# A change to a kernel

A Trainium2 kernel in raw Bass. Each change is traced through the code before it is run; then its result is given, and at the end why.

## The inputs

From the reference program:

~~~python
D_MODEL = 1024
BATCH = 1
SEQ = 256
DEPTH = 2
HEAD_DIM = 64
ROPE_THETA = 10000.0
NORM_EPS = 1e-6
NEG_INF = -1e30
D_FF = 4 * D_MODEL
Q_BLOCK = 128
MAX_POS_OFFSET = 4096
MLA_HEADS = 8
MLA_Q_RANK = 384
MLA_KV_RANK = 256
MLA_NOPE = 64
MLA_ROPE = 32
MLA_V = 64
DIL_CONFIGS = ((128, 1), (512, 4), (2048, 16))
DIL_GROUPS = len(DIL_CONFIGS)
DIL_HEADS = 4
DIFF_HEADS = 4
DIFF_DIM = 64
MOBA_HEADS = 8
MOBA_BLOCK = 256
MOBA_TOPK = 3
MOBA_Q_CHUNK = 32
N_EVEN = (DEPTH + 1) // 2
N_ODD = DEPTH // 2
EVEN_IN = MLA_Q_RANK + MLA_KV_RANK + MLA_ROPE + 3 * DIL_GROUPS * DIL_HEADS * HEAD_DIM
EVEN_OUT = MLA_HEADS * MLA_V + DIL_HEADS * HEAD_DIM
ODD_IN = 3 * DIFF_HEADS * 2 * DIFF_DIM + 3 * MOBA_HEADS * HEAD_DIM
ODD_OUT = DIFF_HEADS * 2 * DIFF_DIM + MOBA_HEADS * HEAD_DIM
DEPTH_2 = 1
GRID_W = 64
CTX_LEN = 256
MIX_WIDTH = D_MODEL // 2
GQA_HEADS = MIX_WIDTH // HEAD_DIM
GQA_KV_HEADS = GQA_HEADS // 4
NA_HEADS = MIX_WIDTH // HEAD_DIM
NA_WIN_ROWS = 8
N_BRANCHES = 4
def setup_inputs(seed=0):
    out = dict(first_inputs(seed))
    for name, value in second_inputs(seed + 1).items():
        if name != "x":
            out[name + "_2"] = value
    return out
def setup_inputs(seed=0):
    import zlib
    import numpy as np
    out = dict(_drawn_inputs(seed))
    spreads = {}
    factors = {'mla_q_lat_norm': 8.0,
     'mla_kv_lat_norm': 5.971,
     'mla_q_norm': 6.568,
     'mla_k_norm': 5.599,
     'dil_q_norm': 8.0,
     'dil_k_norm': 8.0,
     'diff_q_norm': 4.539,
     'diff_k_norm': 8.0,
     'diff_subln': 3.087,
     'moba_q_norm': 8.0,
     'moba_k_norm': 8.0,
     'norm1_g_2': 8.0,
     'q_norm_g_2': 8.0,
     'k_norm_g_2': 8.0,
     'na_rpb_2': 64.0,
     'conv_b_2': 64.0,
     'conv_norm_g_2': 62.477,
     'final_norm_g_2': 8.284,
     'norm2_g_2': 8.0,
     'router_bias_2': 4.167}
    for name, (base, spread) in spreads.items():
        noise = np.random.default_rng([zlib.crc32(name.encode()), seed]).standard_normal(out[name].shape)
        drawn = base * np.exp(spread * noise) if base else spread * noise
        out[name] = __import__('jax').numpy.asarray(drawn.astype(out[name].dtype))
    for name, factor in factors.items():
        out[name] = (out[name] * factor).astype(out[name].dtype)
    return out
~~~

## The kernel

This version passes the check below. Parts that the changes do not touch are left out, as marked.

~~~python
from contextlib import ExitStack
import numpy as np
import concourse.bass as bass
from concourse import mybir
F32 = mybir.dt.float32
I32 = mybir.dt.int32
R32 = mybir.dt.float32r
ALU = mybir.AluOpType
ACT = mybir.ActivationFunctionType
AX = mybir.AxisListType.X
P = 128
D = 1024
SEQ = 256
KT = D // P
TT = SEQ // P
W = 512
FF = 4 * D
HD = 64
EPS = 1e-6
NEG = -1e30
QR, KVR, NOPE, ROPE, MH = 384, 256, 64, 32, 8
QKD = NOPE + ROPE
DIL = ((128, 1), (512, 4), (2048, 16))
DG, DH = 3, 4
E_IN = QR + KVR + ROPE + 3 * DG * DH * HD
E_OUT = MH * HD + DH * HD
O_IN = 6 * 512
NEXP, EFF = 16, 512
GATE0 = 3840
TAPS = 31
PADT = SEQ + TAPS - 1
LAM_INIT = 0.8 - 0.6 * float(np.exp(-0.3))
RING = 4
SLOT = KT * W
NST = 8
TWO_PI = 2.0 * float(np.pi)
PI_LO = 3.1415925
CONSTS = (("ident", 128), ("c0", 128), ("c1", 256), ("d0", 384), ("d1", 768), ("na", 512), ("ax", 128),
          ("invf", 48), ("tri", 16))
DFT = (("CL", 512), ("SL", 512), ("CD", 128), ("SD", 128))
COLS = (("c", 24), ("adab", 144), ("nmix", 16), ("nmlp", 16), ("n1", 8), ("n2", 8), ("qlat", 3), ("kvlat", 2),
        ("subln", 1), ("convw", 124), ("convb", 4), ("convg", 4))
ROWS = (("mlaq", 96), ("mlak", 96), ("dilq", 64), ("dilk", 64), ("diffq", 64), ("diffk", 64), ("mobaq", 64),
        ("mobak", 64), ("gqaq", 64), ("gqak", 64), ("lam", 256), ("rbias", 16))
def offsets(parts):
    at, out = 0, {}
    for name, n in parts:
        out[name] = (at, at + n)
        at += n
    return out, at
def shape_constants():
# ... lines 52 to 69 left out
    out["invf"] = np.tile(np.concatenate([f, f32_])[None], (P, 1))
    out["tri"] = np.tile((np.arange(4)[None, :] < np.arange(4)[:, None]).astype(np.float32).reshape(1, 16), (P, 1))
# ... lines 72 to 79 left out
def weight_stream(t):
    S = []
    def add(name, src, k, n):
        S.append((name, src.rearrange("(k p) n -> p k n", p=P), k, n))
    def mod(l, j):
        w = t["ada_w"][l] if l < 2 else t["w_mod_2"][0]
        add(("mod", l, j), w[:, j * W:(j + 1) * W], KT, W)
    for j in range(4):
        mod(0, j)
    for i in range(6):
        n = min(W, E_IN - i * W)
        add(("ein", i), t["even_w_in"][0][:, i * W:i * W + n], KT, n)
        mod(0, 4 + i)
    mod(0, 10)
    mod(0, 11)
    add(("uq",), t["mla_w_uq"][0].rearrange("r h d -> r (h d)"), 3, 768)
    add(("ukv",), t["mla_w_ukv"][0].rearrange("r h d -> r (h d)"), 2, 1024)
    for n in range(2):
        add(("eout", n), t["even_w_out"][0][:, n * W:(n + 1) * W], 6, W)
    def mlp(l):
        for j in range(FF // W):
            add(("w1", l, j), t["mlp_w1"][l][:, j * W:(j + 1) * W], KT, W)
            for m in mod_in_mlp(j):
                mod(l + 1, m)
            add(("w2", l, j), t["mlp_w2"][l][j * W:(j + 1) * W, :], 4, D)
    mlp(0)
    for i in range(6):
        add(("oin", i), t["odd_w_in"][0][:, i * W:(i + 1) * W], KT, W)
    for n in range(2):
        add(("oout", n), t["odd_w_out"][0][:, n * W:(n + 1) * W], KT, W)
    mlp(1)
    for i, (a, n) in enumerate(IN2):
        add(("in2", i), t["w_in_2"][0][:, a:a + n], KT, n)
    for b in range(4):
        add(("gate", 2 * b), t["w_in_2"][0][:, GATE0 + 2 * b * W:GATE0 + (2 * b + 1) * W], KT, W)
        add(("branch", b), t["w_branch_2"][0, b], 4, D)
        add(("gate", 2 * b + 1), t["w_in_2"][0][:, GATE0 + (2 * b + 1) * W:GATE0 + (2 * b + 2) * W], KT, W)
    for n in range(2):
        add(("out2", n), t["w_out_2"][0][:, n * W:(n + 1) * W], KT, W)
    return S
def mod_in_mlp(j):
    return (j,) if j < 4 else (2 * j - 4, 2 * j - 3)
IN2 = ((0, 512), (512, 256), (768, 512), (1280, 512), (1792, 512), (2304, 512), (2816, 512), (3328, 512))
CTX_AT = {1: 0, 3: 256, 4: 768}
MODSEQ = [(0, j) for j in range(12)] + [(1, j) for j in range(12)]
for _j in range(12):
    MODSEQ += [(2, _j)] + ([(3, _j)] if _j < 4 else [])
def spread(ap, dim, n):
    ap = ap.unsqueeze(dim)
    shape = list(ap.shape)
    shape[dim] = n
    return ap.broadcast_to(shape)
def units():
    out = []
    for ph, heads in (("dil", DH), ("mla", MH), ("diff", 4), ("moba", 8), ("gqa", 8), ("na", 8)):
        out += [(ph, h, t) for h in range(heads) for t in range(TT)]
    return out
def program(nc, t, out):
    stream = weight_stream(t)
    number = {s[0]: n for n, s in enumerate(stream)}
    NSTREAM = len(stream)
    CO, NCO = offsets(CONSTS)
    CC, NCC = offsets(COLS)
    CR, NCR = offsets(ROWS)
    UNITS = units()
    ctx = ExitStack()
    with ctx:
        def sb(name, n, dt=F32):
            return ctx.enter_context(nc.sbuf_tensor(name, [P, n], dt))
        sems = {}
        def S(name):
            if name not in sems:
                sems[name] = ctx.enter_context(nc.semaphore(name))
            return sems[name]
# ... lines 154 to 157 left out
        X = sb("X", TT * D)[:, :].rearrange("p (t n) -> p t n", t=TT)
# ... lines 159 to 161 left out
        U = sb("U", 6144)
        AUX = sb("AUX", 4608)
        QK = sb("QK", 4608)
        def at(name, first, n):
            return nc.alloc_sbuf_tensor_at(name, [P, n], R32, offset=arena + 4 * first)
        WH = at("WH", 0, 4096)[:, :].rearrange("p (s n) -> p s n", s=4)
        WL = at("WL", 4096, 4096)[:, :].rearrange("p (s n) -> p s n", s=4)
        HH = at("HH", 8192, 1024)[:, :].rearrange("p (k n) -> p k n", k=4)
        HL = at("HL", 9216, 1024)[:, :].rearrange("p (k n) -> p k n", k=4)
        XH = at("XH", 10240, 2048)[:, :].rearrange("p (k n) -> p k n", k=KT)
        XL = at("XL", 12288, 2048)[:, :].rearrange("p (k n) -> p k n", k=KT)
        OTb = sb("OT", KT * SEQ)
        OT = OTb[:, :].rearrange("p (k n) -> p k n", k=KT)
        G = sb("G", 4 * D)[:, :].rearrange("p (s n) -> p s n", s=4)
# ... lines 176 to 178 left out
        acc = scratch[:, 0:2 * W].rearrange("p (s n) -> p s n", s=2)
        tmp = scratch[:, 2 * W:4 * W].rearrange("p (s n) -> p s n", s=2)
        nab = scratch[:, :].rearrange("p (s t n) -> p s t n", s=2, t=2)
        ones = sb("ones", P)
        zero = sb("zero", 1)
        cond = sb("cond", 24)
# ... lines 185 to 198 left out
        ps = ctx.enter_context(nc.psum_tensor("ps", [P, 8, W], F32))
        DF, NDFT = offsets(DFT)
# ... lines 201 to 224 left out
        YF = AUX[:, 0:1024].rearrange("p (k n) -> p k n", k=4)
        Z = YF
        YC = AUX[:, 1024:2048].rearrange("p (k n) -> p k n", k=4)
# ... lines 228 to 231 left out
        def chunk(name):
            n = number[name]
            _, _, k, w = stream[n]
            s = n % RING
            return ring[:, s * SLOT:s * SLOT + k * w].rearrange("p (k n) -> p k n", k=k)
        def arrived(eng, name):
            n = number[name]
            eng.wait_ge(S(f"loaded{n % RING}"), 16 * (n // RING + 1))
            return chunk(name)
# ... lines 241 to 257 left out
        def last_in(s):
            return stream[max(range(s, NSTREAM, RING))][0]
        def quarter(w, i):
            return w[:, :, i * P:(i + 1) * P] if w.shape[1] == KT else w[:, i:i + 1, :]
        def split_slot(cu, k):
            return [w[:, cu % 4, :].rearrange("p (k n) -> p k n", k=k) for w in (WH, WL)]
        def expert_unit(e, j, i):
            c, q = (i % 2, i // 2) if i < 8 else (2, i - 8)
            m = 3 * j + c
            s, k = m % RING, KT if c < 2 else 4
            w = ring[:, s * SLOT:(s + 1) * SLOT].rearrange("p (k n) -> p k n", k=k)
            return s, 16 * (loads_of[s] + m // RING + 1) + e * 12, quarter(w, q), KT if c < 2 else 1
        def qkt(off, tiles):
            return QK[:, off:off + tiles * SEQ].rearrange("p (k n) -> p k n", k=tiles)
        mlaQ, mlaK = qkt(0, 8), qkt(2048, 8)
        dilQ, dilK = qkt(0, 6), qkt(1536, 6)
        diffQ, diffK, mobaQ, mobaK = qkt(0, 4), qkt(1024, 4), qkt(2048, 4), qkt(3072, 4)
        gqaQ, gqaK, gqaC = qkt(0, 4), qkt(1024, 1), qkt(1280, 1)
        naQ, naK, naC = qkt(1536, 4), qkt(2560, 4), qkt(3584, 4)
        def half(ap, h, a, n):
            return ap[64 * (h % 2):64 * (h % 2) + 64, h // 2, a:a + n]
        def scores_of(u):
# ... lines 280 to 296 left out
        def softmax_of(u):
            ph, h, t = u
            nk = P * (t + 1)
            if ph == "dil":
                return [(0, DG * nk, con(f"d{t}"))]
            if ph == "diff":
                return [(m * nk, nk, con(f"c{t}")) for m in range(2)]
            if ph in ("mla", "moba"):
                return [(0, nk, con(f"c{t}"))]
            if ph == "gqa":
                return [(0, 2 * SEQ, zero[:, :].broadcast_to([P, W]))]
            return [(0, 2 * SEQ, nab[:, h % 2, t, :])]
# ... lines 309 to 326 left out
        def blocks_of(u):
            return sum(len(v) for _, v in values_of(u))
# ... lines 329 to 331 left out
        def output_of(u):
            ph, h, t = u
            if ph == "diff":
                return OkO[:, t, h * P:(h + 1) * P]
            ok = {"mla": OkE, "dil": OkE, "moba": OkO, "gqa": OkB, "na": OkB}[ph]
            c = (0 if ph in ("mla", "gqa") else 512) + h * HD
            return ok[:, t, c:c + HD]
        def wide(u):
            return u[0] == "dil"
        def pt_bank(i):
            b = 4 if wide(UNITS[i]) else 4 + i % 2
            return ps[:, b:b + 2, :].rearrange("p b n -> p (b n)") if wide(UNITS[i]) else ps[:, b, :]
        def s_bank(i):
            return ps[:, 2 * (i % 2):2 * (i % 2) + 2, :].rearrange("p b n -> p (b n)")
        def span(ph):
            ids = [i for i, u in enumerate(UNITS) if u[0] == ph]
            return ids[0], ids[-1] + 1
# ... lines 349 to 373 left out
        TRPH = ("dil", "mla", "otE", "odd", "otO", "b2", "otB")
        tr0 = {}
        at = 0
        for ph in TRPH:
# ... lines 378 to 404 left out
        HPH = ("dilq", "dilk", "mla", "odd0", "odd1", "odd3", "odd4", "gq", "gk")
        hc0 = {}
        at = 0
        for ph in HPH:
            hc0[ph] = at
            at += len(head_calls(ph))
        def calls_until(ph):
            return hc0[ph] + len(head_calls(ph))
# ... lines 413 to 428 left out
        for ph in ("ein", "lat", "oin", "in2"):
            g0[ph] = at
            at += len(groups(ph))
        def small_loads():
            return [(X, t["x"][0].rearrange("(t p) n -> p t n", p=P)), (consts[:, :], t["consts"]), (cols[:, :], t["cols"]),
                    (rows[:, :], t["rows"].partition_broadcast(P)), (posi[:, :], t["positions"]),
                    (wrt[:, :].rearrange("p (k n) -> p k n", k=KT), t["w_router_2"].rearrange("(k p) n -> p k n", p=P))]
        NSMALL = len(small_loads())
        RES = ("eout", "mlp0", "oout", "mlp1", "out2")
        NORMS = ("mix0", "mlp0", "mix1", "mlp1", "mix2", "ctx2", "mlp2")
# ... lines 439 to 467 left out
        def _(pe):
            mm = nc.tensor.matmul
            pe.wait_ge(S("consts_in"), 16 * NSMALL)
            pe.wait_ge(S("ones_set"), 2)
            def mm3(o, lh, ll, rh, rl, start, stop):
                mm(o, lh, rh, start=start, stop=False)
                mm(o, lh, rl, start=False, stop=False)
                return mm(o, ll, rh, start=False, stop=stop)
            def mod_sum(q):
                pe.wait_ge(S("mod_acc"), q + 1)
                if q:
                    pe.wait_ge(S("mod_fin"), q)
                mm(ps[:, 6, :], ones[:, :], acc[:, q % 2, :], start=True, stop=True).then_inc(S("mod_sum"), 1)
            def norm_transposes(i):
                pe.wait_ge(S("norm_scaled"), 2 * (i + 1))
                for k in range(KT):
                    n = KT * i + k
                    if n >= 4 and k % 2 == 0:
                        pe.wait_ge(S("norm_out"), n - 2)
                    for tt in range(TT):
                        last = nc.tensor.transpose(ps[:, 4 + (k // 2) % 2, 256 * (k % 2) + P * tt:256 * (k % 2) + P * tt + P],
                                                   xs[:, tt, k * P:(k + 1) * P], ident)
                    last.then_inc(S("norm_tr"), 1)
# ... lines 491 to 503 left out
            def head_transposes(ph, j0=0, j1=None):
                for j, (src, dst) in list(enumerate(tr_list(ph)))[j0:j1]:
                    n = tr0[ph] + j
                    if n >= 4 and n % 2 == 0:
                        pe.wait_ge(S("qkt_out"), n - 2)
                    for tt in range(TT):
                        s = src(tt)
                        d = s.shape[-1]
                        last = nc.tensor.transpose(ps[0:d, 4 + (n // 2) % 2, 256 * (n % 2) + P * tt:256 * (n % 2) + P * tt + P],
                                                   s, ident)
                    last.then_inc(S("qkt"), 1)
            def attention(ph):
                a, b = span(ph)
                def score(i):
                    if i >= 2:
                        pe.wait_ge(S("masked"), i - 1)
                    for c, q, k, n in scores_of(UNITS[i]):
                        last = mm(s_bank(i)[:, c:c + n], q, k, start=True, stop=True)
                    last.then_inc(S("scored"), 1)
                def transposes(i):
                    pe.wait_ge(S("exped"), i + 1)
                    lag = 1 if wide(UNITS[i]) else 2
                    if i >= lag:
                        pe.wait_ge(S("pt_out"), i - lag + 1)
                    for j in range(blocks_of(UNITS[i])):
                        last = nc.tensor.transpose(pt_bank(i)[:, j * P:(j + 1) * P], Eb[:, i % 3, j * P:(j + 1) * P], ident)
                    last.then_inc(S("pt"), 1)
                def weigh(i):
                    pe.wait_ge(S("pt_out"), i + 1)
                    if i >= 2:
                        pe.wait_ge(S("o_out"), i - 1)
                    n = 0
                    for (c0, c1), vs in values_of(UNITS[i]):
                        for j, v in enumerate(vs):
                            last = mm(ps[:, 6 + i % 2, c0:c1], PTb[:, i % 2, n * P:(n + 1) * P], v,
                                      start=(j == 0), stop=(j == len(vs) - 1))
                            n += 1
                    last.then_inc(S("weighed"), 1)
                for i in range(a, b + 3):
                    if i < b:
                        score(i)
                    if a <= i - 2 < b:
                        transposes(i - 2)
                    if a <= i - 3:
                        weigh(i - 3)
            def out_projection(name, nk, r):
                for n in range(2):
                    wt = arrived(pe, (name, n))
                    for tt in range(TT):
                        for k in range(nk):
                            last = mm(ps[:, 2 * n + tt, :], (M2 if name == "out2" else OT)[:, k, P * tt:P * tt + P],
                                      wt[:, k, :], start=(k == 0), stop=(k == nk - 1))
                        last.then_inc(S("res"), 1)
            def mlp(l, q0, r):
                qd = [q0]
                for j in range(FF // W):
                    for f in range(4):
                        cu, n = 64 * l + 8 * j + f, 32 * l + 4 * j + f
                        wh, wl = split_slot(cu, KT)
                        pe.wait_ge(S("lo_done"), cu + 1)
                        if n >= 2:
                            pe.wait_ge(S("hid_read"), 3 * (n - 1))
                        for k in range(KT):
                            last = mm3(ps[:, 4 + n % 2, 0:SEQ], wh[:, k, :], wl[:, k, :], XH[:, k, :], XL[:, k, :],
                                       start=(k == 0), stop=(k == KT - 1))
                        last.then_inc(S("hid"), 1)
                    for k in range(4):
                        cu = 64 * l + 8 * j + 4 + k
                        wh, wl = split_slot(cu, 1)
                        pe.wait_ge(S("lo_done"), cu + 1)
                        pe.wait_ge(S("hid_out"), 32 * l + 4 * j + k + 1)
                        for n in range(2):
                            for tt in range(TT):
                                c, cn = slice(P * tt, P * tt + P), slice(n * W, (n + 1) * W)
                                last = mm3(ps[:, 2 * n + tt, :], HH[:, k, c], HL[:, k, c], wh[:, 0, cn], wl[:, 0, cn],
                                           start=(j == 0 and k == 0), stop=(j == 7 and k == 3))
                                if j == 7 and k == 3:
                                    last.then_inc(S("res"), 1)
                        if not (j == 7 and k == 3):
                            last.then_inc(S("w2_used"), 1)
                    for m in mod_in_mlp(j):
                        mod_sum(qd[0])
                        qd[0] += 1
                        if l == 1 and m < 4:
                            mod_sum(qd[0])
                            qd[0] += 1
            for q in range(4):
                mod_sum(q)
            norm_transposes(0)
            pe.wait_ge(S("norm_out"), KT)
            projections("ein", after=lambda name: mod_sum(4 + name[1]) if name[0] == "ein" else None)
            pe.wait_ge(S("lat_scaled"), 1)
            for k in range(5):
# ... lines 597 to 607 left out
            head_transposes("dil")
            pe.wait_ge(S("qkt_out"), tr0["mla"])
            pe.wait_ge(S("proj_out"), g0["oin"])
            pe.wait_ge(S("mod_fin"), 12)
            attention("dil")
            pe.wait_ge(S("roped"), calls_until("mla"))
            head_transposes("mla")
            pe.wait_ge(S("qkt_out"), tr0["otE"])
            attention("mla")
            pe.wait_ge(S("o_out"), span("mla")[1])
            head_transposes("otE")
            pe.wait_ge(S("qkt_out"), tr0["odd"])
            out_projection("eout", 6, 0)
            norm_transposes(1)
            pe.wait_ge(S("split_x"), 1)
            mlp(0, 12, 1)
            norm_transposes(2)
            pe.wait_ge(S("norm_out"), 3 * KT)
            def after_odd(name):
                if name[1] == 4:
                    pe.wait_ge(S("roped"), calls_until("odd1"))
                    head_transposes("odd", 0, 8)
            projections("oin", after_odd)
            pe.wait_ge(S("qkt_out"), tr0["odd"] + 8)
            pe.wait_ge(S("proj_out"), g0["in2"])
            attention("diff")
            pe.wait_ge(S("roped"), calls_until("odd4"))
            head_transposes("odd", 8, 16)
            pe.wait_ge(S("qkt_out"), tr0["otO"])
            attention("moba")
            pe.wait_ge(S("sub_done"), 1)
            pe.wait_ge(S("o_out"), span("moba")[1])
            head_transposes("otO")
            pe.wait_ge(S("qkt_out"), tr0["b2"])
            out_projection("oout", 8, 2)
            norm_transposes(3)
            pe.wait_ge(S("split_x"), 2)
            mlp(1, 24, 3)
            norm_transposes(4)
            norm_transposes(5)
            pe.wait_ge(S("norm_out"), 6 * KT)
            def after_b2(name):
                if name[1] == 3:
                    pe.wait_ge(S("roped"), calls_until("gk"))
                    head_transposes("b2", 0, 6)
                if name[1] == 5:
                    head_transposes("b2", 6, None)
# ... lines 655 to 673 left out
            CL = dft("CL").rearrange("p (t n) -> p t n", t=2)
            SL = dft("SL").rearrange("p (t n) -> p t n", t=2)
# ... lines 676 to 681 left out
            for g in range(4):
                pe.wait_ge(S("dft1_out"), g + 1)
                b, c = 4 + g // 2, SEQ * (g % 2)
                mm(ps[:, b, c:c + SEQ], dft("CD"), Z12[:, g, 0:SEQ], start=True, stop=False)
                mm(ps[:, b, c:c + SEQ], dft("SD"), Z12[:, g, SEQ:2 * SEQ], start=False, stop=True).then_inc(S("dft2"), 1)
            pe.wait_ge(S("dft2_out"), 4)
            pe.wait_ge(S("conv_sq"), 1)
# ... lines 689 to 755 left out
        def _(act):
            A = nc.scalar.activation
            for dst, src in small_loads():
                act.dma_start(dst, src).then_inc(S("consts_in"), 16)
            act.wait_ge(S("consts_in"), 16 * NSMALL)
            A(cond[:, :], col("c"), ACT.Silu).then_inc(S("cond"), 1)
            act.wait_ge(S("angles"), 2)
            A(rope[:, 0:192], rope[:, 0:192], ACT.Sin).then_inc(S("sines"), 1)
            A(lam[:, 2:4], lam[:, 0:2], ACT.Exp).then_inc(S("lam_exp"), 1)
            def square_sums(i, src):
                for tt in range(TT):
                    A(xs[:, tt, :], src[:, tt, :], ACT.Square, accum_out=ss[:, 2 * (i % 2) + tt:2 * (i % 2) + tt + 1]) \
                        .then_inc(S("norm_sq"), 1)
            def norm_out(i, dst):
                l, v = ((0, 0), (0, 3), (1, 0), (1, 3), (2, 0), (3, 0), (2, 3))[i]
                act.wait_ge(S("coef"), i + 1)
                for k in range(KT):
                    act.wait_ge(S("norm_tr"), KT * i + (k | 1) + 1)
                    p = ps[:, 4 + (k // 2) % 2, 256 * (k % 2):256 * (k % 2) + 256]
                    ins = A(dst[:, k, :], p, ACT.Identity, bias=modc[:, l, v, k:k + 1], scale=coef[:, i, k:k + 1])
                    if i in (1, 3, 6):
                        ins = A(XH[:, k, :], p, ACT.Identity, bias=modc[:, l, v, k:k + 1], scale=coef[:, i, k:k + 1])
                    ins.then_inc(S("norm_out"), 1)
            def proj_out(ph, place, only=None):
                for j, (name, _, nk, tt, c, w) in enumerate(groups(ph)):
                    if only is not None and name[1] not in only:
                        continue
                    g = g0[ph] + j
                    act.wait_ge(S("proj"), g + 1)
                    cps = place(j, name, tt, c, w, ps[:, g % 4, 0:w])
                    for dst, src, *scale in cps:
                        last = A(dst, src, ACT.Copy, scale=scale[0] if scale else 1.0)
                    last.then_inc(S("proj_out"), 1)
            def qkt_out(ph, j0=0, j1=None):
                for j, (src, dst) in list(enumerate(tr_list(ph)))[j0:j1]:
                    n = tr0[ph] + j
                    act.wait_ge(S("qkt"), (n | 1) + 1)
                    d = dst.shape[0]
                    gain = col("subln")[:, 0:1] if ph == "otO" and j < 4 else 1.0
                    A(dst, ps[0:d, 4 + (n // 2) % 2, 256 * (n % 2):256 * (n % 2) + 256], ACT.Copy, scale=gain) \
                        .then_inc(S("qkt_out"), 1)
            def head_squares(ph, projected):
                act.wait_ge(S("proj_out"), projected)
                for n, (x, *_) in enumerate(head_calls(ph)):
                    c = hc0[ph] + n
                    if c >= 2:
                        act.wait_ge(S("heads_summed"), c - 1)
                    h, d = x.shape[1], x.shape[2]
                    A(sqb[:, c % 2, 0:h * d].rearrange("p (h d) -> p h d", h=h), x, ACT.Square).then_inc(S("heads_sq"), 1)
            def attention(ph):
                a, b = span(ph)
                for i in range(a, b + 2):
                    if i < b:
                        act.wait_ge(S("masked"), i + 1)
                        for j, (c, n, _) in enumerate(softmax_of(UNITS[i])):
                            last = A(Eb[:, i % 3, c:c + n], Eb[:, i % 3, c:c + n], ACT.Exp, bias=mx[:, i % NST, j:j + 1],
                                     scale=-1.0, accum_out=sm[:, i % NST, j:j + 1])
                        last.then_inc(S("exped"), 1)
                    if i - 2 >= a:
                        m = i - 2
                        n = P * blocks_of(UNITS[m])
                        act.wait_ge(S("pt"), m + 1)
                        if m >= 2:
                            act.wait_ge(S("weighed"), m - 1)
                        A(PTb[:, m % 2, 0:n], pt_bank(m)[:, 0:n], ACT.Copy).then_inc(S("pt_out"), 1)
            def mlp_hi(l, u):
                j, i = u // 8, u % 8
                cu = 64 * l + u
                w = arrived(act, ("w1", l, j) if i < 4 else ("w2", l, j))
                if u >= 4:
                    if i < 4:
                        act.wait_ge(S("w2_used"), 31 * l + 4 * (j - 1) + i + 1)
                    else:
                        act.wait_ge(S("hid"), 32 * l + 4 * j + i - 4 + 1)
                A(split_slot(cu, KT if i < 4 else 1)[0], quarter(w, i % 4), ACT.Copy).then_inc(S("hi_done"), 1)
            def mlp(l):
                for n in range(32):
                    m = 32 * l + n
                    act.wait_ge(S("hid"), m + 1)
                    if m >= 2:
                        act.wait_ge(S("hid_out"), m - 1)
                    r, sq = tmp[:, m % 2, 0:SEQ], tmp[:, m % 2, SEQ:2 * SEQ]
                    A(r, ps[:, 4 + m % 2, 0:SEQ], ACT.Relu).then_inc(S("hid_read"), 1)
                    act.wait_ge(S("hid_read"), 3 * m + 1)
                    A(HH[:, n % 4, :], r, ACT.Square).then_inc(S("hid_read"), 1)
                    A(sq, r, ACT.Square).then_inc(S("hid_read"), 1)
                    mlp_hi(l, 8 * (n // 4) + 4 + n % 4)
                    if n % 4 == 3 and n < 31:
                        for f in range(4):
                            mlp_hi(l, 8 * (n // 4 + 1) + f)
# ... lines 846 to 859 left out
            for k in range(5):
                act.wait_ge(S("lat_tr"), min((k | 1) + 1, 5))
                gain = col("qlat")[:, k:k + 1] if k < 3 else col("kvlat")[:, k - 3:k - 2]
                A(cT[:, k, :], ps[:, 4 + (k // 2) % 2, 256 * (k % 2):256 * (k % 2) + 256], ACT.Copy, scale=gain) \
                    .then_inc(S("lat_out"), 1)
            def lat_place(j, name, tt, c, w, p):
                if name[0] == "uq":
                    return [(AUX[:, 768 * tt + c:768 * tt + c + w], p)]
                h0 = c // P
                v = p.rearrange("p (h d) -> p h d", d=P)
                return [(Km[:, tt, h0:h0 + 4, 0:NOPE], v[:, :, 0:NOPE]), (Vm[:, tt, h0:h0 + 4, :], v[:, :, NOPE:])]
# ... lines 871 to 910 left out
            def in2_place(j, name, tt, c, w, p):
                i = name[1]
                seen = [g for g in groups("in2")[:j] if g[0] == name]
                if len(seen) >= 2:
                    return [(Uc[:, tt, CTX_AT[i]:CTX_AT[i] + w], p)]
                dst = U2[:, tt, IN2[i][0]:IN2[i][0] + w]
                if i == 0:
                    return [(dst.rearrange("p (j g d) -> p g j d", g=2, d=HD), p.rearrange("p (g j d) -> p g j d", g=2, d=HD))]
                return [(dst, p, HD ** -0.5) if i == 2 else (dst, p)]
# ... lines 920 to 953 left out
            def expert_hi(e, j, i):
                s, load, w, k = expert_unit(e, j, i)
                act.wait_ge(S(f"loaded{s}"), load)
                if i < 3:
                    act.wait_ge(S("w2_used"), 62 + 3 * j - 2 + i + e * 3)
                elif i == 3:
                    act.wait_ge(S("res"), 20 + 4 * j + e * 4)
                elif i % 2 == 0:
                    act.wait_ge(S("gate_used"), 4 * j + (i - 4) // 2 + 1 + e * 4)
                else:
                    act.wait_ge(S("merge"), 32 + 4 * j + (i - 4) // 2 + 1 + e * 4)
                A(split_slot(i, k)[0], w, ACT.Copy).then_inc(S("hi_done"), 1)
# ... lines 966 to 970 left out
            def expert(e, j, last=False):
                def silu(f):
                    act.wait_ge(S("merge"), 32 + 4 * j + f + 1 + e * 4)
                    act.wait_ge(S("merge_out"), 32 + 4 * j + f - 1 + e * 4)
                    A(tmp[:, f % 2, 0:SEQ], ps[:, 4 + f % 2, 0:SEQ], ACT.Silu).then_inc(S("merge_act"), 1)
                for f in range(4):
                    expert_hi(e, j, 4 + 2 * f)
                    expert_hi(e, j, 5 + 2 * f)
                    silu(f)
                if not last:
                    for i in range(4):
                        expert_hi(e, j + 1, i)
# ... lines 983 to 990 left out
        def _(pool):
            pool.memset(ones[:, :], 1.0).then_inc(S("ones_set"), 1)
            pool.memset(zero[:, :], 0.0).then_inc(S("ones_set"), 1)
            pool.wait_ge(S("consts_in"), 16 * NSMALL)
            def gate_bias(l):
                for i, v in enumerate((2, 5)):
                    b = (t["ada_b"][l] if l < 2 else t["b_mod_2"][0])[v * D:(v + 1) * D]
                    pool.dma_start(G[:, 2 * (l % 2) + i, :], b.partition_broadcast(P)) \
                        .then_inc(S(f"gate_bias{l}"), 16)
            links = [0]
            def link(ins):
                links[0] += 1
                ins.then_inc(S("pool_chain"), 1)
                pool.wait_ge(S("pool_chain"), links[0])
            def rotate(ph):
                for n, (x, _, _, cos, sin, r0, pairs) in enumerate(head_calls(ph)):
# ... lines 1007 to 1027 left out
                    pool.wait_ge(S("roped"), hc0[ph] + n + 1)
            def mlp(l):
                for j in range(FF // W):
                    for i in range(8):
                        cu = 64 * l + 8 * j + i
                        hi, lo = split_slot(cu, KT if i < 4 else 1)
                        src = quarter(chunk(("w1", l, j) if i < 4 else ("w2", l, j)), i % 4)
                        pool.wait_ge(S("hi_done"), cu + 1)
                        pool.tensor_tensor(out=lo, in0=src, in1=hi.bitcast(F32), op=ALU.subtract).then_inc(S("lo_done"), 1)
            def expert(e, j):
                for i in range(12):
                    _, _, src, k = expert_unit(e, j, i)
                    hi, lo = split_slot(i, k)
                    pool.wait_ge(S("hi_done"), 128 + 12 * j + i + 1 + e * 12)
                    pool.tensor_tensor(out=lo, in0=src, in1=hi.bitcast(F32), op=ALU.subtract).then_inc(S("lo_done"), 1)
            def na_bias(h):
                if h >= 2:
                    pool.wait_ge(S("masked"), span("na")[0] + 2 * (h - 1))
                pool.dma_start(nab[:, h % 2, :, 0:256], t["na_bias"][h].rearrange("(t p) n -> p t n", p=P)) \
                    .then_inc(S("nab_in"), 16)
            def na_mask(h):
                pool.wait_ge(S("nab_in"), 16 * (h + 1))
                pool.tensor_tensor(out=nab[:, h % 2, :, 0:256], in0=nab[:, h % 2, :, 0:256],
                                   in1=con("na").rearrange("p (t n) -> p t n", t=2), op=ALU.add).then_inc(S("nab"), 1)
# ... lines 1052 to 1080 left out
        def _(dve):
            V = nc.vector
            chain = [0]
            def link(ins):
                chain[0] += 1
                ins.then_inc(S("dve_chain"), 1)
                dve.wait_ge(S("dve_chain"), chain[0])
            def ts(o, i, a, b=None, p=ALU.mult, q=ALU.add):
                if b is None:
                    return V.tensor_scalar(o, i, a, None, p)
                return V.tensor_scalar(o, i, a, b, p, q)
            def tt_(o, a, b, op=ALU.mult):
                return V.tensor_tensor(o, a, b, op)
            def stt(o, a, s, b, p=ALU.mult, q=ALU.add):
                return V.scalar_tensor_tensor(out=o, in0=a, scalar=s, in1=b, op0=p, op1=q)
            def rstd(y, x, inv_n, scale=None):
                n = x.shape[-1]
                v, xh = (wn[:, i, 0:n] for i in range(2))
                link(ts(v, x, inv_n, EPS))
                ts(xh, v, -0.5)
                link(ts(y.bitcast(I32), v.bitcast(I32), -0.5, 1597463007.0))
                for _ in range(3):
                    link(tt_(v, y, y))
                    link(tt_(v, v, xh))
                    link(stt(y, v, 1.5, y, ALU.add, ALU.mult))
                if scale is not None:
                    link(ts(y, y, scale))
            def norm_heads(ph):
                for n, (x, gain, scale, *_) in enumerate(head_calls(ph)):
                    c = hc0[ph] + n
                    h, d = x.shape[1], x.shape[2]
                    dve.wait_ge(S("heads_sq"), c + 1)
                    V.reduce_sum(ss[:, 16:16 + h], sqb[:, c % 2, 0:h * d].rearrange("p (h d) -> p h d", h=h), axis=AX) \
                        .then_inc(S("heads_summed"), 1)
                    dve.wait_ge(S("heads_summed"), c + 1)
                    rstd(wn[:, 2, 0:h], ss[:, 16:16 + h], 1.0 / d, scale)
                    link(tt_(x, x, spread(wn[:, 2, 0:h], 2, d)))
                    tt_(x, x, spread(gain, 1, h)).then_inc(S("heads_scaled"), 1)
            def mod_acc(q):
                l, j = MODSEQ[q]
                name = ("mod", min(l, 2), j)
                w = arrived(dve, name)
                a = acc[:, q % 2, :]
                c0 = 8 * min(l, 3) if l > 1 else 0
                c0 = {0: 0, 1: 0, 2: 8, 3: 16}[l]
                link(ts(a, w[:, 0, :], cond[:, c0:c0 + 1]))
                for k in range(1, KT):
                    ins = stt(a, w[:, k, :], cond[:, c0 + k:c0 + k + 1], a)
                    if k < KT - 1:
                        link(ins)
                ins.then_inc(S("mod_acc"), 1)
            def mod_fin(q):
                l, j = MODSEQ[q]
                v, hf = j // 2, j % 2
                dve.wait_ge(S("mod_sum"), q + 1)
                p = ps[:, 6, :]
                if v in (2, 5):
                    dve.wait_ge(S(f"gate_bias{l}"), 32)
                    g = G[:, 2 * (l % 2) + v // 3, hf * W:(hf + 1) * W]
                    tt_(g, g, p, ALU.add).then_inc(S("mod_fin"), 1)
                    dve.wait_ge(S("mod_fin"), q + 1)
                    return
                w4 = mtmp.rearrange("p (c n) -> p c n", c=4)
                link(tt_(w4, p.rearrange("p (c n) -> p c n", c=4), spread(ident, 1, 4)))
                m = modc[:, l, v, 4 * hf:4 * hf + 4]
                link(V.reduce_sum(m, w4, axis=AX))
                bias = col("adab")[:, 48 * min(l, 2) + 8 * v + 4 * hf:48 * min(l, 2) + 8 * v + 4 * hf + 4]
                tt_(m, m, bias, ALU.add).then_inc(S("mod_fin"), 1)
                dve.wait_ge(S("mod_fin"), q + 1)
            def norm(i, src):
                l, v = ((0, 1), (0, 4), (1, 1), (1, 4), (2, 1), (3, 1), (2, 4))[i]
                gain = (col("nmix")[:, 0:8], col("nmlp")[:, 0:8], col("nmix")[:, 8:16], col("nmlp")[:, 8:16],
                        col("n1"), col("n1"), col("n2"))[i]
                stt(coef[:, i, :], modc[:, l, v, :], 1.0, gain, ALU.add, ALU.mult).then_inc(S("coef"), 1)
                dve.wait_ge(S("norm_sq"), 2 * i + 2)
                r = ss[:, 4:6]
                rstd(r, ss[:, 2 * (i % 2):2 * (i % 2) + 2], 1.0 / D)
                for tt in range(TT):
                    ts(xs[:, tt, :], src[:, tt, :], r[:, tt:tt + 1]).then_inc(S("norm_scaled"), 1)
            def split_x(i, n):
                for k in range(KT):
                    dve.wait_ge(S("norm_out"), KT * i + k + 1)
                    last = tt_(XL[:, k, :], hT[:, k, :], XH[:, k, :].bitcast(F32), ALU.subtract)
                last.then_inc(S("split_x"), 1)
            def mlp_lo(l, j):
                for f in range(4):
                    n = 32 * l + 4 * j + f
                    dve.wait_ge(S("hid_read"), 3 * n + 3)
                    tt_(HL[:, f, :], tmp[:, n % 2, SEQ:2 * SEQ], HH[:, f, :].bitcast(F32), ALU.subtract) \
                        .then_inc(S("hid_out"), 1)
            def mlp(l, q):
                q0 = q
                for j in range(FF // W):
                    mlp_lo(l, j)
                    for m in mod_in_mlp(j):
                        for _ in range(2 if l == 1 and m < 4 else 1):
                            mod_acc(q)
                            if q > q0:
                                mod_fin(q - 1)
                            q += 1
                mod_fin(q - 1)
            def residual(r, s):
                for n in range(2):
                    for tt in range(TT):
                        m = 2 * n + tt
                        dve.wait_ge(S("res"), 4 * r + m + 1)
                        link(tt_(xs[:, tt, n * W:(n + 1) * W], ps[:, m, :], G[:, s, n * W:(n + 1) * W]))
                        x = X[:, tt, n * W:(n + 1) * W]
                        tt_(x, x, xs[:, tt, n * W:(n + 1) * W], ALU.add).then_inc(S("res_out"), 1)
                dve.wait_ge(S("res_out"), 4 * r + 4)
            def attention(ph, between=None):
                a, b = span(ph)
                for i in range(a, b + 4):
                    if i < b:
                        dve.wait_ge(S("scored"), i + 1)
                        if i >= 3:
                            dve.wait_ge(S("pt"), i - 2)
                        if ph == "na" and i % 2 == 0:
                            dve.wait_ge(S("nab"), (i - a) // 2 + 1)
                        for j, (c, n, mask) in enumerate(softmax_of(UNITS[i])):
                            pc = j * W
                            last = V.tensor_tensor_reduce(out=Eb[:, i % 3, c:c + n], in0=s_bank(i)[:, pc:pc + n], in1=mask[:, 0:n],
                                                          scale=-1.0, scalar=3e38, op0=ALU.add, op1=ALU.min,
                                                          accum_out=mx[:, i % NST, j:j + 1])
                        last.then_inc(S("masked"), 1)
                    if a <= i - 4:
                        m = i - 4
                        dve.wait_ge(S("weighed"), m + 1)
                        o = ps[:, 6 + m % 2, :]
                        n = 2 if ph == "diff" else 1
                        link(V.reciprocal(rc[:, m % NST, 0:n], sm[:, m % NST, 0:n]))
                        if ph == "diff":
                            t2 = wn[:, 2, 0:P]
                            link(stt(t2, o[:, P:2 * P], rc[:, m % NST, 1:2], spread(lam[:, 5], 1, P), ALU.mult, ALU.mult))
                            stt(output_of(UNITS[m]), o[:, 0:P], rc[:, m % NST, 0:1], t2).then_inc(S("o_out"), 1)
                        else:
                            ts(output_of(UNITS[m]), o[:, 0:HD], rc[:, m % NST, 0:1]).then_inc(S("o_out"), 1)
                    if between:
                        between(i)
            def sub_norm():
                dve.wait_ge(S("o_out"), span("diff")[1])
                sq = hTb[:, 0:1024].rearrange("p (t h d) -> p t h d", t=2, h=4)
                o = OkO[:, :, 0:512].rearrange("p t (h d) -> p t h d", h=4)
                for tt in range(TT):
                    last = tt_(sq[:, tt], o[:, tt], o[:, tt])
                link(last)
                link(V.reduce_sum(ss[:, 16:24], hTb[:, 0:1024].rearrange("p (g d) -> p g d", d=P), axis=AX))
                rstd(wn[:, 2, 0:8], ss[:, 16:24], 1.0 / P, 1.0 - LAM_INIT)
                for tt in range(TT):
                    last = tt_(o[:, tt], o[:, tt], spread(wn[:, 2, 4 * tt:4 * tt + 4], 2, P))
                last.then_inc(S("sub_done"), 1)
            cw = col("convw").rearrange("p (c j) -> p c j", c=4)
            TAP_ORDER = [TAPS // 2] + [j for j in range(TAPS) if j != TAPS // 2]
# ... lines 1234 to 1265 left out
            link(tt_(tm, tm, sn, ALU.max))
            ts(cs, tm, -1.0, float(np.pi / 2)).then_inc(S("angles"), 1)
            lv = row("lam").rearrange("p (i d) -> p i d", i=4)
            for i in range(2):
                link(V.tensor_tensor_reduce(out=rw[:, 3, 0:64], in0=lv[:, 2 * i, :], in1=lv[:, 2 * i + 1, :], scale=1.0,
                                            scalar=0.0, op0=ALU.mult, op1=ALU.add, accum_out=lam[:, i:i + 1]))
            V.engine_nop().then_inc(S("angles"), 1)
            dve.wait_ge(S("cond"), 1)
            for q in range(4):
                mod_acc(q)
# ... lines 1276 to 1299 left out
            for q in (7, 8):
                mod_acc(q)
                mod_fin(q - 1)
            norm_heads("dilk")
            for q in (9, 10, 11):
                mod_acc(q)
                mod_fin(q - 1)
            mod_fin(11)
            norm_heads("mla")
            attention("dil")
            attention("mla")
            residual(0, 0)
            norm(1, X)
            split_x(1, 0)
            mlp(0, 12)
            residual(1, 1)
            norm(2, X)
            for c in (0, 1, 3, 4):
                norm_heads(f"odd{c}")
            attention("diff")
            attention("moba", between=lambda i: sub_norm() if i == span("moba")[0] + 4 else None)
            residual(2, 2)
            norm(3, X)
            split_x(3, 1)
            mlp(1, 24)
            residual(3, 3)
            norm(4, X)
            dve.wait_ge(S("ctx_in"), 16)
            dve.wait_ge(S("norm_tr"), 5 * KT)
            norm(5, ctx_x)
            norm_heads("gq")
            norm_heads("gk")
            for f in range(4):
                dve.wait_ge(S("glu_sig"), f + 1)
# ... lines 1334 to 1367 left out
            tri = con("tri").rearrange("p (a b) -> p a b", a=4)
            def ranks(dst, v, n, w1, w2):
                for g in range(n):
                    a = spread(v[:, g, :], 1, 4)
                    b = spread(v[:, g, :], 2, 4)
                    tt_(w1[:, g], a, b, ALU.is_gt)
                    last = tt_(w2[:, g], a, b, ALU.is_equal)
                link(last)
                link(tt_(w2, w2, spread(tri, 1, n)))
                link(tt_(w1, w1, w2, ALU.add))
                link(V.reduce_sum(dst, w1, axis=AX))
# ... lines 1379 to 1396 left out
            with dve.Fori(0, NEXP // 4) as it:
                e = it * 4
                for j in range(4):
# ... lines 1400 to 1407 left out
                    for n in range(2):
                        for tt in range(TT):
# ... lines 1410 to 1413 left out
                            y = accY[:, tt, n * W:(n + 1) * W]
                            stt(y, ps[:, m, :], gt[:, bass.ds(16 * tt + e + j, 1)], y).then_inc(S("res_out"), 1)
            dve.wait_ge(S("res_out"), 20 + 4 * NEXP)
            for tt in range(TT):
# ... lines 1418 to 1423 left out
            for tt in range(TT):
                stt(xs[:, tt, :], X[:, tt, :], ss[:, 4 + tt:5 + tt], G[:, 2, :], ALU.mult, ALU.mult).then_inc(S("final_done"), 1)
def kernel(**inputs):
    import concourse.bacc as _bacc
# ... lines 1428 to 1430 left out
    def col(v):
        return v.reshape(-1, P).T
# ... lines 1433 to 1452 left out
    aps = {n: nc.dram_tensor("in_" + n, v.shape, mybir.dt.from_np(v.dtype), kind="ExternalInput").ap() for n, v in arr.items()}
    out = nc.dram_tensor("out_0", (1, SEQ, D), F32, kind="ExternalOutput").ap()
# ... lines 1455 to 1458 left out
~~~

## The check

Each version is built for the chip and then run in the instruction-level simulator with its race detector on. The run must end, and the outputs must be finite and agree with the reference within bounds. A version can fail by a data race, a semaphore race, a deadlock, NaN or inf, wrong values, a read of memory that it has not written, or a refusal by the build. The simulator fills memory that was never written with NaN and refuses most reads of bytes that still belong to an earlier tile. The race detector takes semaphore waits and drains, with what follows from them, as order. Queue order serves between TensorE's matmuls and transposes, except in the row-tile case below; on another engine it does not order a compute instruction's write after an earlier compute instruction's read, whatever the distance. It also counts as data races, when nothing orders them, two engines on one PSUM bank and 32-partition quadrant, reads included; two matmuls from different row tiles of one tiling mode into one bank and quadrant; and two Pool instructions in which different Q7 cores both read or both write the same 16 partitions, the cores being counted from each operand's start partition. A wait on an engine's compute instruction covers its earlier compute instructions. Most reads of SBUF or PSUM bytes last written under another tensor's name are refused, padding included.

## Change 1, to the kernel above

~~~diff
--- before.py
+++ after.py
@@ -94,17 +94,21 @@
     mod(0, 11)
     add(("uq",), t["mla_w_uq"][0].rearrange("r h d -> r (h d)"), 3, 768)
     add(("ukv",), t["mla_w_ukv"][0].rearrange("r h d -> r (h d)"), 2, 1024)
+    for j in MOD_IN_ATT["mla"][0][1]:
+        mod(1, j)
     for n in range(2):
         add(("eout", n), t["even_w_out"][0][:, n * W:(n + 1) * W], 6, W)
     def mlp(l):
         for j in range(FF // W):
             add(("w1", l, j), t["mlp_w1"][l][:, j * W:(j + 1) * W], KT, W)
-            for m in mod_in_mlp(j):
+            add(("w2", l, j), t["mlp_w2"][l][j * W:(j + 1) * W, :], 4, D)
+            for m in mod_in_mlp(l, j):
                 mod(l + 1, m)
-            add(("w2", l, j), t["mlp_w2"][l][j * W:(j + 1) * W, :], 4, D)
     mlp(0)
     for i in range(6):
         add(("oin", i), t["odd_w_in"][0][:, i * W:(i + 1) * W], KT, W)
+    for j in MOD_IN_ATT["moba"][0][1]:
+        mod(2, j)
     for n in range(2):
         add(("oout", n), t["odd_w_out"][0][:, n * W:(n + 1) * W], KT, W)
     mlp(1)
@@ -117,8 +121,11 @@
     for n in range(2):
         add(("out2", n), t["w_out_2"][0][:, n * W:(n + 1) * W], KT, W)
     return S
-def mod_in_mlp(j):
-    return (j,) if j < 4 else (2 * j - 4, 2 * j - 3)
+def mod_in_mlp(l, j):
+    if l == 0:
+        return (4 + j,)
+    return (2 + j,) if j < 6 else (2 * j - 4, 2 * j - 3)
+MOD_IN_ATT = {"mla": ((1, (0, 1, 2, 3)), 12, 4), "moba": ((2, (0, 1)), 24, 4)}
 IN2 = ((0, 512), (512, 256), (768, 512), (1280, 512), (1792, 512), (2304, 512), (2816, 512), (3328, 512))
 CTX_AT = {1: 0, 3: 256, 4: 768}
 MODSEQ = [(0, j) for j in range(12)] + [(1, j) for j in range(12)]
@@ -267,6 +274,8 @@
             s, k = m % RING, KT if c < 2 else 4
             w = ring[:, s * SLOT:(s + 1) * SLOT].rearrange("p (k n) -> p k n", k=k)
             return s, 16 * (loads_of[s] + m // RING + 1) + e * 12, quarter(w, q), KT if c < 2 else 1
+        def mod_bank(q):
+            return 1 if any(q0 <= q < q0 + n for _, q0, n in MOD_IN_ATT.values()) else 6
         def qkt(off, tiles):
             return QK[:, off:off + tiles * SEQ].rearrange("p (k n) -> p k n", k=tiles)
         mlaQ, mlaK = qkt(0, 8), qkt(2048, 8)
@@ -477,7 +486,7 @@
                 pe.wait_ge(S("mod_acc"), q + 1)
                 if q:
                     pe.wait_ge(S("mod_fin"), q)
-                mm(ps[:, 6, :], ones[:, :], acc[:, q % 2, :], start=True, stop=True).then_inc(S("mod_sum"), 1)
+                mm(ps[:, mod_bank(q), :], ones[:, :], acc[:, q % 2, :], start=True, stop=True).then_inc(S("mod_sum"), 1)
             def norm_transposes(i):
                 pe.wait_ge(S("norm_scaled"), 2 * (i + 1))
                 for k in range(KT):
@@ -546,6 +555,8 @@
                         transposes(i - 2)
                     if a <= i - 3:
                         weigh(i - 3)
+                    if ph in MOD_IN_ATT and (i - a) % 4 == 1 and i - a >= 5:
+                        mod_sum(MOD_IN_ATT[ph][1] + (i - a) // 4 - 1)
             def out_projection(name, nk, r):
                 for n in range(2):
                     wt = arrived(pe, (name, n))
@@ -581,7 +592,7 @@
                                     last.then_inc(S("res"), 1)
                         if not (j == 7 and k == 3):
                             last.then_inc(S("w2_used"), 1)
-                    for m in mod_in_mlp(j):
+                    for m in mod_in_mlp(l, j):
                         mod_sum(qd[0])
                         qd[0] += 1
                         if l == 1 and m < 4:
@@ -617,10 +628,11 @@
             pe.wait_ge(S("o_out"), span("mla")[1])
             head_transposes("otE")
             pe.wait_ge(S("qkt_out"), tr0["odd"])
+            pe.wait_ge(S("mod_fin"), 16)
             out_projection("eout", 6, 0)
             norm_transposes(1)
             pe.wait_ge(S("split_x"), 1)
-            mlp(0, 12, 1)
+            mlp(0, 16, 1)
             norm_transposes(2)
             pe.wait_ge(S("norm_out"), 3 * KT)
             def after_odd(name):
@@ -639,10 +651,11 @@
             pe.wait_ge(S("o_out"), span("moba")[1])
             head_transposes("otO")
             pe.wait_ge(S("qkt_out"), tr0["b2"])
+            pe.wait_ge(S("mod_fin"), 28)
             out_projection("oout", 8, 2)
             norm_transposes(3)
             pe.wait_ge(S("split_x"), 2)
-            mlp(1, 24, 3)
+            mlp(1, 28, 3)
             norm_transposes(4)
             norm_transposes(5)
             pe.wait_ge(S("norm_out"), 6 * KT)
@@ -1116,24 +1129,30 @@
                     rstd(wn[:, 2, 0:h], ss[:, 16:16 + h], 1.0 / d, scale)
                     link(tt_(x, x, spread(wn[:, 2, 0:h], 2, d)))
                     tt_(x, x, spread(gain, 1, h)).then_inc(S("heads_scaled"), 1)
-            def mod_acc(q):
+            def mod_acc(q, k0=0, k1=KT):
                 l, j = MODSEQ[q]
-                name = ("mod", min(l, 2), j)
-                w = arrived(dve, name)
+                w = arrived(dve, ("mod", min(l, 2), j))
                 a = acc[:, q % 2, :]
-                c0 = 8 * min(l, 3) if l > 1 else 0
                 c0 = {0: 0, 1: 0, 2: 8, 3: 16}[l]
-                link(ts(a, w[:, 0, :], cond[:, c0:c0 + 1]))
-                for k in range(1, KT):
-                    ins = stt(a, w[:, k, :], cond[:, c0 + k:c0 + k + 1], a)
+                for k in range(k0, k1):
+                    c = cond[:, c0 + k:c0 + k + 1]
+                    ins = ts(a, w[:, k, :], c) if k == 0 else stt(a, w[:, k, :], c, a)
                     if k < KT - 1:
                         link(ins)
-                ins.then_inc(S("mod_acc"), 1)
+                    else:
+                        ins.then_inc(S("mod_acc"), 1)
+            def mod_between(ph, i):
+                _, q0, n = MOD_IN_ATT[ph]
+                r = i - span(ph)[0]
+                if r % 4 == 3 and r >= 7:
+                    mod_fin(q0 + r // 4 - 1)
+                if r < 4 * n:
+                    mod_acc(q0 + r // 4, 2 * (r % 4), 2 * (r % 4) + 2)
             def mod_fin(q):
                 l, j = MODSEQ[q]
                 v, hf = j // 2, j % 2
                 dve.wait_ge(S("mod_sum"), q + 1)
-                p = ps[:, 6, :]
+                p = ps[:, mod_bank(q), :]
                 if v in (2, 5):
                     dve.wait_ge(S(f"gate_bias{l}"), 32)
                     g = G[:, 2 * (l % 2) + v // 3, hf * W:(hf + 1) * W]
@@ -1172,7 +1191,7 @@
                 q0 = q
                 for j in range(FF // W):
                     mlp_lo(l, j)
-                    for m in mod_in_mlp(j):
+                    for m in mod_in_mlp(l, j):
                         for _ in range(2 if l == 1 and m < 4 else 1):
                             mod_acc(q)
                             if q > q0:
@@ -1307,21 +1326,25 @@
             mod_fin(11)
             norm_heads("mla")
             attention("dil")
-            attention("mla")
+            attention("mla", between=lambda i: mod_between("mla", i))
             residual(0, 0)
             norm(1, X)
             split_x(1, 0)
-            mlp(0, 12)
+            mlp(0, 16)
             residual(1, 1)
             norm(2, X)
             for c in (0, 1, 3, 4):
                 norm_heads(f"odd{c}")
             attention("diff")
-            attention("moba", between=lambda i: sub_norm() if i == span("moba")[0] + 4 else None)
+            def between_moba(i):
+                if i == span("moba")[0] + 4:
+                    sub_norm()
+                mod_between("moba", i)
+            attention("moba", between=between_moba)
             residual(2, 2)
             norm(3, X)
             split_x(3, 1)
-            mlp(1, 24)
+            mlp(1, 28)
             residual(3, 3)
             norm(4, X)
             dve.wait_ge(S("ctx_in"), 16)
~~~

### Trace

1. The hunks, in order.
   - `weight_stream`: `mod(1, 0..3)` now sits between `ukv` and `eout`, and `mod(2, 0..1)` between `oin` and `oout`. In `mlp`, `w2` now comes before `mod`. Touches ring slots and the `loaded*` semaphores.
   - `mod_in_mlp(l, j)` and `MOD_IN_ATT`: which mods belong to which MLP step or attention phase.
   - `mod_bank(q)`: PSUM bank 1 for q 12..15 and 24..27, else 6.
   - PE `mod_sum`: uses that bank. PE `attention` calls it at offsets 5, 9, ...
   - PE: `mod_fin` waits of 16 and 28 before the out projections, and MLP starts of 16 and 28.
   - DVE: `mod_acc` is split by k, `mod_between` is new, and `mod_fin` reads the new bank.
   - MLP starts are 16 and 28, the mla call gains a `between` lambda, and moba's lambda is replaced by `between_moba`.

2. Do the q numbers still match MODSEQ? MODSEQ[12..15] is (1,0)..(1,3), the four mods streamed in mla. `mlp(0)` gives 4+j for j 0..7, so q 16..23 are (1,4)..(1,11). MODSEQ[24..27] is (2,0),(3,0),(2,1),(3,1): two chunks, four sums. `mlp(1)` gives m=2 and m=3, each done twice (q 28..31), then 4..7 once (32..35), then 8,9 and 10,11 (36..39). MODSEQ has 24+12+4 = 40 entries. PE and DVE use the same `l == 1 and m < 4` rule, so the counts agree.

3. Trips of the mla loop; 16 units, r = i-a. PE runs r 0..18 and calls `mod_sum` at 5, 9, 13, 17 with q = 12, 13, 14, 15. DVE runs r 0..19. `mod_acc(12, 0, 2)` is at r=0, (12, 6, 8) at r=3, (13, ...) at r 4..7, and (15, 6, 8) at r=15. `mod_fin` comes at r = 7, 11, 15, 19 with q = 12..15. Every sum has one increment and one fin. moba also has 16 units, with q 24..27.

4. Can the two engines block each other?
   - PE r=5 needs `mod_acc` >= 13, made at DVE r=3, which needs `scored` only from PE r=3.
   - DVE r=7 `mod_fin(12)` needs `mod_sum` >= 13 from PE r=5. Its own `scored` wait needs PE r=7, and PE score(7) needs units through r=5 masked.
   - PE r=9 needs `mod_acc` >= 14 and `mod_fin` >= 13, both from DVE r=7.
   - PE r=17 needs `mod_acc` >= 16 and `mod_fin` >= 15, from DVE r=15, whose furthest wait is on PE r=15.
   - DVE r=19 needs PE r=17 and the weigh at PE r=18.
   
   The waits always point backwards, so no cycle.

5. Is bank 1 free during mla and moba? `s_bank` gives banks 0,1 or 2,3. For `("mla", "moba")` `softmax_of` yields one piece of at most 256 columns with `pc = 0`, so only bank 0 or 2 is read. `scores_of` is partly left out, but the read columns show where the scores must land. Earlier phases do use bank 1: diff puts map 1 at column 512. By r=5 PE has executed `pe.wait_ge(S("masked"), i - 1)`, i.e. through unit a+3, which covers all dil or diff units and every DVE read of bank 1.

6. Could tiling clash in that bank? moba scores come from 64-partition halves, while the `ones` matmul has K=128. They land in different banks, and the older diff matmuls in bank 1 were waited for through `scored` then `masked`. Transposes use banks 4,5 and weighing 6,7. The Trainium skill's PSUM page makes a collision a matter of bank and quadrant, so PE writing bank 0 while DVE reads bank 1 is allowed.

7. Bank 1 on the way out. `out_projection` writes bank 2n+tt, including bank 1. The last DVE read there is `mod_fin(15)` or (27), and `pe.wait_ge(S("mod_fin"), 16)` or 28 comes first. In `mod_fin` the PSUM read is linked before the increment-carrying add, so that wait covers it. For bank 6 in the MLP, `o_out` up to the phase's end is awaited before the transposes.

8. Is `acc` reused early? q=12 uses half 0, last read by `mod_sum(10)`; q=13 uses half 1, last read by `mod_sum(11)`; both finished at `mod_fin(11)`. q=14 begins at r=8, after `mod_fin(12)` at r=7 waited for the reader. At r=7 `mod_fin(12)` precedes the tail of q=13 in the other half. q=16 follows the same rule. Closed.

9. The split accumulation. k=0..6 each go through `link`, so k=2 at the next unit reads a completed value. This matters because the Trainium skill's VectorE page says DRAIN does not make a same-engine read-after-write safe. k=7 increments `mod_acc`, and its reader, PE, waits for that. The removed `c0` line was overwritten by the dict anyway.

10. Ring at the new places. Four slots, loads taken to be in stream order; `last_use` is partly left out. `mod(1,0..3)` take the slots of mod10, mod11, `uq` and `ukv`, all consumed before mla attention. `eout0`, `eout1`, `w1_0`, `w2_0` then replace `mod(1,0..3)`, released by `mod_acc` 13..16, which never wait on them. In moba, `mod(2,0)` and `mod(2,1)` replace `oin` 2 and 3, `oout` replaces `oin` 4 and 5, and `w1_0` waits for the second use of `mod(2,0)` (q 25). No load waits for a later user.

11. Ring inside the MLP: w1_0, w2_0, m_0, w1_1, w2_1, m_1, w1_2. w2_1 replaces w1_0, m_1 replaces w2_0, w1_2 replaces m_0. ACT needs w1_2 after j=1's last unit, and m_0 was consumed by DVE in j=0. At j=6, l=1: w1_6, w2_6, m8, m9, w1_7; m9 replaces the mod of j=5 and w1_7 replaces w1_6, free after `lo_done`. DVE `mod_fin(m8)` waits for PE after its w2 block, whose inputs (`hid_out`, `lo_done`) do not need that fin. The double trips at j=0,1 run the same way.

12. Totals: mods are 12+12+12 = 36 both before and after, so NSTREAM and every number from `in2` onward are unchanged, and so is the expert ring.

13. Consumers of `modc` and G. q 12..15 are v 0 and 1 of layer 1, needed only by norm 2; q 24..27 are v=0. No gate rows are touched in attention. The gate mods 4 and 5 move earlier inside each MLP. Their `gate_bias` DMA is issued in omitted Pool code, but `mlp` was already waiting for it mid-body, and Pool's `mlp` helper issues no such DMA itself. So it must already precede the MLP on Pool.

14. What else does `mod_fin` write? `mtmp`, whose placement is omitted. If it shared bytes with `Eb`, `PTb` or the `QK` operands, attention would break; no printed line says so. `sub_norm` uses `hTb`, `ss` and `wn`, which mod work does not touch. Operand kinds are unchanged, with a single PSUM input to the DVE multiply.

15. Forecast: the printed lines close every ordering found. The riskiest new access is bank 1 written by `mod_sum` between scores; it is closed by the one-piece `softmax_of`, the `masked` wait and the `mod_fin` waits of 16 and 28. The remaining doubt is the unseen placement of `mtmp` and the body of `last_use`. A pass is expected.

Verdict before the run: it passes the check (chance of passing: 86 in 100).

### Result

The version passed the check.

## Why change 1 passed

A near version failed with a data race:

~~~text
PsumBankConflict: PSUM bank conflict (core 0): PE WRITE(ps) and the earlier DVE READ(ps) both use PSUM bank 1, partitions 0-31, and nothing orders them: the earlier instruction is DVE instruction #450 and engine PE is only synchronized with DVE instructions through #449.
Prior Instruction I-11757 : DVE TensorTensor wait:S[mod_sum]>=16 out=[dt.float32@wn_set:[[768, 128], [1, 512]]] in=[dt.float32@ps_set+512:[[4096, 128], [1, 512]], dt.float32@consts_set:[[2368, 128], [0, 4], [1, 128]]] op=AluOpType.mult  update:S[dve_chain]++1
[cut]
~~~

From that version to this one:

~~~diff
--- before.py
+++ after.py
@@ -629,4 +629,5 @@
             head_transposes("otE")
             pe.wait_ge(S("qkt_out"), tr0["odd"])
+            pe.wait_ge(S("mod_fin"), 16)
             out_projection("eout", 6, 0)
             norm_transposes(1)
@@ -651,4 +652,5 @@
             head_transposes("otO")
             pe.wait_ge(S("qkt_out"), tr0["b2"])
+            pe.wait_ge(S("mod_fin"), 28)
             out_projection("oout", 8, 2)
             norm_transposes(3)
~~~

The weakest point is bank 1 at the end of an attention phase. In DVE `attention("mla")` the last trip (r = 19) issues the final `o_out` increment. Only then does `between` run `mod_fin(15)`, which reads `ps[:, mod_bank(q), :]`, that is bank 1.

PE's older waits, `pe.wait_ge(S("o_out"), span("mla")[1])` and the `qkt_out` wait, stop short of that read. `out_projection("eout", 6, 0)` then writes bank `2 * n + tt`, which is bank 1 for n = 0, tt = 1.

The near version lacks `pe.wait_ge(S("mod_fin"), 16)`, and its message shows this gap. The earlier access is a DVE TensorTensor with `wait:S[mod_sum]>=16` reading `ps_set+512`, which is the multiply in `mod_fin(15)`. PE is synchronized only through #449, likely the last `o_out` instruction; the read is #450. The PE writer is not printed, but is likely the `eout` matmul.

With the wait, the multiply and reduction are linked before the add that raises `mod_fin` to 16, so the read precedes the write. The wait for 28 does the same for `mod_fin(27)` before `oout` (its absence alone: not run).

The rule, no two engines unordered on one PSUM bank and quadrant, comes from the check and the message; the Trainium skill's PSUM page also calls it a hardware error.

The trace in hindsight. The forecast was right. Step 7 decided it: it names `mod_fin(15)` as the last bank 1 read and the 16 and 28 waits that close it. Steps 3 to 5 recount correctly. Step 14 is false where it says `sub_norm` uses "`hTb`, `ss` and `wn`, which mod work does not touch". The message shows the `mod_fin` multiply writing 512 elements at `wn_set`, so `mtmp` overlaps at least the first slice of `wn`. This is harmless: `rstd` is linked, `sub_norm` runs at r = 4 and `mod_fin(24)` at r = 7. That also answers the doubt about where `mtmp` lies; it is not in `Eb`, `PTb` or `QK`. Steps 10 (load release), 5 (`scores_of`) and 13 (`gate_bias`) rested partly on left-out lines; the pass settles them for the simulator.

To carry over. When work with its own PSUM bank is interleaved into a phase, check that the bank's next access by another engine is ordered after that work's last read, for example by a wait on that work's own semaphore or on a later compute instruction of the engine that reads the bank, since the last read may follow the increment that marked the phase's end.
